# A change to a kernel

A Trainium2 kernel in Tile. Each change is traced through the code before it is run; then its result is given, and at the end why.

## The inputs

From the reference program:

~~~python
D_MODEL = 1024
BATCH = 1
SEQ = 256
DEPTH = 1
CHUNK = 64
MEM_LEN = 256
CONV_DIM = D_MODEL
CONV_WIDTH = 3
SB_HEADS = 16
SB_HEAD_DIM = 64
SB_DIM = SB_HEADS * SB_HEAD_DIM
SB_BLOCK = 128
X_HEADS = 4
X_HEAD_DIM = 256
X_DIM = X_HEADS * X_HEAD_DIM
N_BRANCH = 3
D_FF = 4 * D_MODEL
EPS = 1e-6
IN_SPLITS = [CONV_DIM, CONV_DIM, CONV_DIM, SB_DIM, SB_DIM, SB_DIM, X_DIM, N_BRANCH * D_MODEL]
IN_COLS = int(sum(IN_SPLITS))
DEPTH_2 = 2
FOX_HEADS = 8
FOX_HEAD_DIM = 64
FOX_WIDTH = FOX_HEADS * FOX_HEAD_DIM
RET_HEADS = 4
RET_HEAD_DIM = 128
RET_WIDTH = RET_HEADS * RET_HEAD_DIM
MIX_WIDTH = FOX_WIDTH + RET_WIDTH
IN_COLS_2 = 3 * FOX_WIDTH + FOX_HEADS + 4 * RET_WIDTH
D_FF_2 = 4 * D_MODEL
Q_BLOCK = 128
RET_CHUNK = 128
ROPE_BASE = 10000.0
LN_EPS = 1e-5
GN_EPS = 1e-5
DEEPNORM_ALPHA = (2 * DEPTH_2) ** 0.25
DEEPNORM_BETA = (8 * DEPTH_2) ** -0.25
_drawn_inputs = setup_inputs
def setup_inputs(seed=0):
    out = dict(first_inputs(seed))
    for name, value in second_inputs(seed + 1).items():
        if name != "x":
            out[name + "_2"] = value
    return out
def setup_inputs(seed=0):
    import zlib
    import numpy as np
    out = dict(_drawn_inputs(seed))
    spreads = {}
    factors = {'g_mix': 2.689,
     'g_mem': 8.0,
     'q_norm_g': 8.0,
     'k_norm_g': 8.0,
     'g_mlp': 3.034,
     'ret_gn_g_2': 8.0}
    for name, (base, spread) in spreads.items():
        noise = np.random.default_rng([zlib.crc32(name.encode()), seed]).standard_normal(out[name].shape)
        drawn = base * np.exp(spread * noise) if base else spread * noise
        out[name] = __import__('jax').numpy.asarray(drawn.astype(out[name].dtype))
    for name, factor in factors.items():
        out[name] = (out[name] * factor).astype(out[name].dtype)
    return out
~~~

## The kernel

This version passes the check below. Parts that the changes do not touch are left out, as marked.

~~~python
from contextlib import ExitStack
import numpy as np
import concourse.bass as bass
import concourse.tile as tile
from concourse import mybir
from concourse._compat import with_exitstack
F32 = mybir.dt.float32
F32R = mybir.dt.float32r
BF16 = mybir.dt.bfloat16
AF = mybir.ActivationFunctionType
ALU = mybir.AluOpType
AX = mybir.AxisListType
D = 1024
S = 256
DFF = 4096
NB = 5
RB = 5
WMAX = 2112
EPS = 1e-6
LN_EPS = 1e-5
ALPHA = 4.0 ** 0.25
EXPLN = "natural_log_exp_and_others"
SIGM = "sigmoid_and_others"
SILU = "silu_and_others"
# ... lines 25 to 65 left out
def build_plan():
    plan = []
    def wa(key, w, l, c0, n=256):
        plan.append((key, w, l, 0, 8, c0, n))
    def wb(key, w, l, c0, k0):
        plan.append((key, w, l, 128 * k0, 4, c0, 512))
    def mlp(tag, wu, wd, l):
        for n in range(2):
            for j in range(2):
                wb((tag, "up", n, j), wu, l, 512 * n, 4 * j)
        for g in range(2, 8):
            for c in (2 * g, 2 * g + 1):
                wa((tag, "up", c), wu, l, 256 * c)
            for n in range(2):
                wb((tag, "dn", g - 2, n), wd, l, 512 * n, 4 * (g - 2))
        for n in range(2):
            for g in (6, 7):
                wb((tag, "dn", g, n), wd, l, 512 * n, 4 * g)
# ... lines 84 to 86 left out
    for i in range(4):
# ... lines 88 to 91 left out
        wa(("cb", i), "w_in", 0, 1024 + 256 * i)
    def wbb(key, w, c0):
        for j in range(2):
            wb((*key, j), w, 0, c0, 4 * j)
    for b, wn in ((0, "w_conv_out"), (1, "w_sb_out")):
        for n in range(2):
            wbb(("gate", b, n), "w_in", GT0 + 1024 * b + 512 * n)
            wbb(("wy", b, n), wn, 512 * n)
    for h in range(2):
        wbb(("xk", h), "w_mem_kv", 512 * h)
        wbb(("xq", h), "w_in", XQ0 + 512 * h)
        wbb(("xv", h), "w_mem_kv", 1024 + 512 * h)
    for n in range(2):
        wbb(("gate", 2, n), "w_in", GT0 + 2048 + 512 * n)
    for n in range(2):
        wbb(("wy", 2, n), "w_x_out", 512 * n)
    for n in range(2):
        for j in range(2):
# ... lines 110 to 130 left out
def pack_weights(inputs):
    plan = build_plan()
    flat = np.empty(sum(128 * k * n for _, _, _, _, k, _, n in plan), np.float32)
    o = 0
    for _, w, l, r0, k, c0, n in plan:
        for h in range(2):
            r = r0 + 64 * k * h
            m = 64 * k * n
            flat[o:o + m].reshape(128, k // 2, n)[:] = (
                inputs[w][l, r:r + 64 * k, c0:c0 + n].reshape(k // 2, 128, n).transpose(1, 0, 2))
            o += m
    return flat
class Stream:
    def __init__(self, nc, raw_pool, w_pool, flat):
        self.nc, self.raw_pool, self.w_pool, self.flat = nc, raw_pool, w_pool, flat
        self.plan = [(p[0], p[4], p[6]) for p in build_plan()]
        self.dma_i = self.split_i = self.used = self.freed = self.off = 0
        self.raws, self.tiles = {}, {}
        self.main = []
        self.extra = None
        self.extra_used = -1
    def lend(self, pool, last):
        self.extra = (pool, [p[0] for p in self.plan].index(last))
        self.extra_used = -1
    def slot(self, c):
        if self.extra is not None and c <= self.extra[1] and self.extra_used < self.freed:
            return 2
        return 1 if len(self.main) < NB or self.main[-NB] < self.freed else 0
    def room(self):
        c, h = divmod(self.split_i, 2)
        return c < len(self.plan) and (h == 1 or self.slot(c) > 0)
    def load(self, upto=RB):
        while self.dma_i < min(2 * len(self.plan), self.split_i + upto):
            _, k, n = self.plan[self.dma_i // 2]
            m = k * n // 2
            r = self.raw_pool.tile([128, WMAX // 2], F32, tag="raw", name="raw")[:, :m]
            self.nc.sync.dma_start(r, self.flat[self.off:self.off + 128 * m].rearrange("(p m) -> p m", p=128))
            self.off += 128 * m
            self.raws[self.dma_i] = r
            self.dma_i += 1
    def piece(self):
# ... lines 172 to 174 left out
        if h == 0:
# ... lines 176 to 180 left out
            self.tiles[c] = tuple(p.tile([128, WMAX], F32R, tag=t, name=t) for t in ("whi", "wlo"))
        hi, lo = (t[:, h * m:(h + 1) * m] for t in self.tiles[c])
        raw = self.raws.pop(self.split_i)
        nc.scalar.copy(hi, raw)
        nc.vector.tensor_tensor(lo, raw, hi.bitcast(F32), op=ALU.subtract)
        self.split_i += 1
        self.load()
    def pump(self, n):
        if self.split_i // 2 - self.used < 3:
            n += 1
        for _ in range(n):
            if self.room():
                self.piece()
    def get(self, key):
        c = self.used
        assert self.plan[c][0] == key, (self.plan[c][0], key)
        while self.split_i < 2 * (c + 1):
            assert self.room()
            self.piece()
        self.used += 1
        _, k, n = self.plan[c]
        return tuple(t[:, :k * n].rearrange("p (k n) -> p k n", n=n) for t in self.tiles.pop(c))
    def free(self, n=1):
        self.freed += n
@with_exitstack
def block_kernel(ctx: ExitStack, tc: tile.TileContext, a: dict, out: bass.AP, upto=None, dbg=None):
    nc = tc.nc
    ctx.enter_context(tc.manual_schedule())
    def pool(stack, name, bufs=1, side="left", space=None):
        kw = {} if space is None else {"space": space}
        return stack.enter_context(tc.tile_pool(name=name, bufs=bufs, side=side, reuse_waits="tile", **kw))
    kp = pool(ctx, "const")
    rp = pool(ctx, "raw", RB)
    wp = pool(ctx, "wts", NB)
    ap = pool(ctx, "act")
    accp = pool(ctx, "acc", 4, space=bass.MemoryType.PSUM)
    psum = ExitStack()
    ctx.push(psum)
    cur_ps = [None]
    sm = pool(ctx, "small", 4)
    def acc():
        return accp.tile([128, 512], F32, tag="acc", name="acc")
    def psum_mode(banks):
        psum.close()
        cur_ps[0] = (pool(psum, "aux", 4 // banks, space=bass.MemoryType.PSUM), banks)
    def aux():
        assert cur_ps[0][1] == 2
        return cur_ps[0][0].tile([128, 1024], F32, tag="aux", name="aux")
    def bank():
        assert cur_ps[0][1] == 1
        return cur_ps[0][0].tile([128, 512], F32, tag="bank", name="bank")
    psum_mode(2)
    W = Stream(nc, rp, wp, a["wpack"])
    sides = []
    def tick(n=1):
        for g in list(sides):
            if next(g, "end") == "end":
                sides.remove(g)
        W.pump(n)
    def start_side(g, now=True):
        if now:
            if next(g, "end") == "end":
                return
        sides.append(g)
    def finish(gens):
        while any(g in sides for g in gens):
            tick(0)
    def drain_sides():
        while sides:
            tick(0)
    cur_set = [None]
    def act_set(name):
        if cur_set[0] != name:
            nc.scalar.preload_act_table_set(name)
            cur_set[0] = name
    def tt(o, x, y, op):
        nc.vector.tensor_tensor(o, x, y, op=op)
    def stt(o, x, s, y, op0, op1):
        nc.vector.scalar_tensor_tensor(out=o, in0=x, scalar=s, in1=y, op0=op0, op1=op1)
    def split(hi, lo, src):
        nc.scalar.copy(hi, src)
        tt(lo, src, hi.bitcast(F32), ALU.subtract)
    def split_scaled(hi, lo, src, s):
        nc.scalar.mul(hi, src, s)
        stt(lo, src, s, hi.bitcast(F32), ALU.mult, ALU.subtract)
    def mm3(o, lh, ll, rh, rl, first, last):
        nc.tensor.matmul(o, lhsT=lh, rhs=rh, start=first, stop=False, skip_group_check=True)
        nc.tensor.matmul(o, lhsT=lh, rhs=rl, start=False, stop=False, skip_group_check=True)
        nc.tensor.matmul(o, lhsT=ll, rhs=rh, start=False, stop=last, skip_group_check=True)
    def heads(o, q, k):
        hs = [slice(64 * h, 64 * h + 64) for h in range(2)]
        for i, (a, b) in enumerate(((0, 0), (0, 1), (1, 0))):
            for h in range(2):
                nc.tensor.matmul(o[:, h, :], lhsT=q[a][hs[h]], rhs=k[b][hs[h]], start=i == 0, stop=i == 2,
                                 skip_group_check=True)
    def mm(o, l, r, first=True, last=True):
        nc.tensor.matmul(o, lhsT=l, rhs=r, start=first, stop=last, skip_group_check=True)
    def unit_a(o, w, nt, x):
        for k in range(8):
            ns = slice(nt * 128, nt * 128 + 128)
            mm3(o, w[0][:, k, ns], w[1][:, k, ns], x[0][:, k, :], x[1][:, k, :], k == 0, k == 7)
    def unit_b(o, w, t, x, k0=0, first=True, last=True):
        nk = w[0].shape[1]
        ts = slice(t * 128, t * 128 + 128)
        for k in range(nk):
            mm3(o, x[0][:, k0 + k, ts], x[1][:, k0 + k, ts], w[0][:, k, :], w[1][:, k, :],
                first and k == 0, last and k == nk - 1)
    def stream_a(key, x):
        w = W.get(key)
        p = acc()
        pv = p.rearrange("p (n t) -> p n t", n=2)
        unit_a(pv[:, 0, :], w, 0, x)
        tick()
        unit_a(pv[:, 1, :], w, 1, x)
        W.free()
        return pv
    def stream_b(key, x):
        p = [acc(), acc()]
        for j in range(2):
            w = W.get((*key, j))
            for t in range(2):
                unit_b(p[t], w, t, x, 4 * j, j == 0, j == 1)
                if t:
                    W.free()
                if not (j and t):
                    tick()
        return p
    xt = ap.tile([128, 2, D], F32, tag="tok8", name="x")
    act_set(EXPLN)
    st0 = ExitStack()
    ph0 = pool(st0, "ph0", side="right")
    xsrc = a["x"][0].rearrange("(t p) d -> p t d", p=128)
    for h in range(2):
        (nc.sync, nc.scalar)[h].dma_start(xt[:, 0, 512 * h:512 * h + 512], xsrc[:, 0, 512 * h:512 * h + 512])
    gmix = ph0.tile([128, D], F32, name="gmix")
    nc.sync.dma_start(gmix, a["g_mix"][0].partition_broadcast(128))
    ident = kp.tile([128, 128], F32, name="ident")
    nc.scalar.dma_start(ident, a["c1"][:, 0:128])
    W.load(2)
    nc.sync.dma_start(xt[:, 1, :], xsrc[:, 1, :])
    W.load()
    mh = kp.tile([128, 4], F32, name="mh")
    nc.gpsimd.memset(mh, -0.5)
    wz = ph0.tile([128, 512], BF16, name="wz")
    nc.vector.memset(wz, 0.0)
    warm = acc()
    for _ in range(13):
        nc.tensor.matmul(warm, lhsT=wz[:, 0:128], rhs=wz, start=True, stop=True)
    def rstd_of(o, ss, n, scale, eps):
        v = sm.tile([128, 4], F32, tag="v", name="v")
        nc.vector.tensor_scalar(v[:, :n], ss, scale, eps, op0=ALU.mult, op1=ALU.add)
        nc.gpsimd.tensor_tensor(o, v[:, :n], mh[:, :n], op=ALU.pow)
    def transposes(o, src, n):
        for k in range(n):
            nc.tensor.transpose(o[:, k * 128:(k + 1) * 128], src[:, k * 128:(k + 1) * 128], ident)
    def to_T(src, xT, t):
        ts = slice(t * 128, t * 128 + 128)
        for h in range(2):
            p = acc()
            transposes(p, src[:, 512 * h:512 * h + 512], 4)
            ks = slice(4 * h, 4 * h + 4)
            split(xT[0][:, ks, ts], xT[1][:, ks, ts], p.rearrange("p (k t) -> p k t", k=4))
    def rms_tok(src, gb, dst):
        ss = sm.tile([128, 1], F32, tag="ss", name="ss")
        rs = sm.tile([128, 1], F32, tag="rs", name="rs")
        nc.scalar.activation(dst, src, AF.Square, accum_out=ss)
        rstd_of(rs, ss, 1, 1.0 / D, EPS)
        stt(dst, src, rs, gb, ALU.mult, ALU.mult)
    def new_xT():
        return (ap.tile([128, 8, S], F32R, tag="xTh", name="xTh"), ap.tile([128, 8, S], F32R, tag="xTl", name="xTl"))
    hT = new_xT()
    ht = [ph0.tile([128, D], F32, name=f"ht{t}") for t in range(2)]
    ss = sm.tile([128, 2], F32, tag="ss2", name="ss2")
    rs = sm.tile([128, 1], F32, tag="rs", name="rs")
    for h in range(2):
        hs = slice(512 * h, 512 * h + 512)
        nc.scalar.activation(ht[0][:, hs], xt[:, 0, hs], AF.Square, accum_out=ss[:, h:h + 1])
    tt(ss[:, 0:1], ss[:, 0:1], ss[:, 1:2], ALU.add)
    rstd_of(rs, ss[:, 0:1], 1, 1.0 / D, EPS)
    for h in range(2):
        hs = slice(512 * h, 512 * h + 512)
        stt(ht[0][:, hs], xt[:, 0, hs], rs, gmix[:, hs], ALU.mult, ALU.mult)
    W.pump(0)
    to_T(ht[0], hT, 0)
    W.pump(0)
    def h_side():
        rms_tok(xt[:, 1, :], gmix, ht[1])
        yield
        yield
        to_T(ht[1], hT, 1)
        st0.close()
    start_side(h_side())
    yst = ExitStack()
    yp = pool(yst, "ycur")
    mp = pool(yst, "merged")
    def ycur(name):
        return (yp.tile([128, 8, S], F32R, tag="yh", name=name + "h", bufs=2),
                yp.tile([128, 8, S], F32R, tag="yl", name=name + "l", bufs=2))
    v = None
    for n in range(2):
        ws = [W.get(("sv", n, j)) for j in range(2)]
        pp = [acc(), acc()]
        for t, j in ((0, 0), (0, 1), (1, 0), (1, 1)) if n == 0 else ((0, 0), (1, 0), (0, 1), (1, 1)):
            unit_b(pp[t], ws[j], t, hT, 4 * j, j == 0, j == 1)
            if t == 1:
                W.free()
            tick()
            if j == 1:
                if v is None:
                    finish(sides)
                    v = ap.tile([128, 2, D], F32, tag="tok8", name="v")
                nc.scalar.copy(v[:, t, 512 * n:512 * n + 512], pp[t])
    st1 = ExitStack()
    sp = pool(st1, "sb", side="right")
    smask = sp.tile([128, 768], F32, name="smask")
    dmask = sp.tile([128, 128], F32, name="dmask")
    nc.gpsimd.dma_start(smask, a["c1"][:, 128:896])
    nc.gpsimd.dma_start(dmask, a["c1"][:, 896:1024])
    cw = sp.tile([128, 8, 3], F32, name="cw")
    nc.gpsimd.dma_start(cw, a["conv_w"])
    qs = tuple(sp.tile([128, 2, S], F32R, name=f"q{i}") for i in range(2))
    kb = tuple(sp.tile([128, 2, S], F32R, name=f"kb{i}") for i in range(2))
    u = sp.tile([128, 2, S + 2], F32, name="u")
    nc.vector.memset(u[:, :, 0:2], 0.0)
    yc = ycur("yc")
    osb = ycur("osb")
    def sb_pair(g, nt, delay, gap):
        for _ in range(delay):
            yield
        zz = aux().rearrange("p (h k) -> p h k", h=2)[:, :, 0:384]
        heads(zz[:, :, 0:256], [x[:, nt, 128:256] for x in qs], [x[:, nt, :] for x in kb])
        heads(zz[:, :, 256:384], [x[:, nt, 0:128] for x in qs], [x[:, nt, 0:128] for x in kb])
        e = sp.tile([128, 768], F32, tag="e", name="e")
        r = sp.tile([128, 768], F32, tag="r", name="r", bufs=2)
        e3, r3 = (x.rearrange("p (h k) -> p h k", h=2) for x in (e, r))
        act_set(EXPLN)
        nc.scalar.activation(e3, zz, AF.Abs)
        nc.scalar.activation(e, e, AF.Exp, scale=-1.0)
        nc.scalar.activation(e, e, AF.Ln, bias=1.0)
        stt(e3, zz, 0.0, e3, ALU.max, ALU.add)
        nc.vector.tensor_tensor_scan(r[:, ::-1], smask[:, ::-1], e[:, ::-1], 0.0, op0=ALU.mult, op1=ALU.add)
        tt(r3, zz, r3, ALU.subtract)
        yield
        act_set(EXPLN)
        nc.scalar.activation(r, r, AF.Exp)
        d = r3[:, :, 128:384].rearrange("p h (b k) -> p h b k", b=2)
        tt(d, d, dmask.unsqueeze(1).unsqueeze(1).to_broadcast([128, 2, 2, 128]), ALU.mult)
        for _ in range(gap):
            yield
        p = aux()
        for h in range(2):
            o = 384 * h
            for i, c in enumerate((128, 256, 0)):
                nc.tensor.transpose(p[:, o + 128 * i:o + 128 * i + 128], r3[:, h, c:c + 128], ident)
        pt = sp.tile([128, 2, 384], F32, tag="pt", name="pt")
        nc.scalar.copy(pt, p[:, 0:768].rearrange("p (h c) -> p h c", h=2))
        for _ in range(3):
            yield
        o = acc()
        pair = 2 * g + nt
        for h in range(2):
            c = (2 * pair + h) * 64
            oo = o[64 * h:64 * h + 64, 0:256]
            mm(oo, v[:, 0, c:c + 64], pt[:, h, 128:384], True, False)
            mm(oo[:, 128:256], v[:, 1, c:c + 64], pt[:, h, 0:128], False, True)
        split(osb[0][:, pair, :], osb[1][:, pair, :], o[:, 0:256])
    for i in range(4):
        p = stream_a(("sq", i), hT)
        split_scaled(qs[0], qs[1], p, 0.125)
        tick()
        p = stream_a(("sk", i), hT)
        split(kb[0], kb[1], p)
        tick()
        sides.append(sb_pair(i, 0, 2, 3))
        sides.append(sb_pair(i, 1, 6, 4))
        p = stream_a(("ch", i), hT)
        chs = sp.tile([128, 2, S], F32, tag="chs", name="chs")
        nc.scalar.copy(chs, p)
        tick()
        p = stream_a(("cc", i), hT)
        tt(u[:, :, 2:], p, chs, ALU.mult)
        cv = sp.tile([128, 2, S], F32, tag="cv", name="cv")
        for nt in range(2):
            ct = 2 * i + nt
            nc.vector.tensor_scalar(cv[:, nt, :], u[:, nt, 0:S], cw[:, ct, 0:1], None, op0=ALU.mult)
            stt(cv[:, nt, :], u[:, nt, 1:S + 1], cw[:, ct, 1:2], cv[:, nt, :], ALU.mult, ALU.add)
            stt(cv[:, nt, :], u[:, nt, 2:S + 2], cw[:, ct, 2:3], cv[:, nt, :], ALU.mult, ALU.add)
        tick()
        p = stream_a(("cb", i), hT)
        tt(cv, p, cv, ALU.mult)
        split(yc[0][:, 2 * i:2 * i + 2, :], yc[1][:, 2 * i:2 * i + 2, :], cv)
        tick()
    merged = mp.tile([128, 2, D], F32, name="merged")
    def gate(b, n, dst):
        p = stream_b(("gate", b, n), hT)
        act_set(SIGM)
        for t in range(2):
            nc.scalar.activation(dst[:, t, :], p[t], AF.Sigmoid)
        tick()
    gst = ExitStack()
    gp = pool(gst, "gate")
    for n in range(2):
        sg = gp.tile([128, 2, 512], F32, tag="sg", name="sg")
        gate(0, n, sg)
        p = stream_b(("wy", 0, n), yc)
        for t in range(2):
            tt(merged[:, t, 512 * n:512 * n + 512], p[t], sg[:, t, :], ALU.mult)
        tick()
    drain_sides()
    st1.close()
    st3 = ExitStack()
    mtp = pool(st3, "memld", side="right")
    memT = ycur("memT")
    def mem_side():
        gm = mtp.tile([128, D], F32, name="gmem")
        nc.sync.dma_start(gm, a["g_mem"][0].partition_broadcast(128))
        mt = [mtp.tile([128, D], F32, name=f"mem{t}") for t in range(2)]
        for t in range(2):
            nc.sync.dma_start(mt[t], a["mem"][0, t * 128:(t + 1) * 128, :])
        for _ in range(4):
            yield
        mn = [mtp.tile([128, D], F32, name=f"mn{t}") for t in range(2)]
        for t in range(2):
            rms_tok(mt[t], gm, mn[t])
            yield
        yield
        for t in range(2):
            to_T(mn[t], memT, t)
            yield
    start_side(mem_side())
    for n in range(2):
        ns = slice(512 * n, 512 * n + 512)
        sg = gp.tile([128, 2, 512], F32, tag="sg", name="sg")
        gate(1, n, sg)
        p = stream_b(("wy", 1, n), osb)
        for t in range(2):
            tt(sg[:, t, :], p[t], sg[:, t, :], ALU.mult)
            tt(merged[:, t, ns], merged[:, t, ns], sg[:, t, :], ALU.add)
        tick()
    drain_sides()
    st3.close()
    st2 = ExitStack()
    xp = pool(st2, "xattn", side="right")
    gq = xp.tile([128, S], F32, name="gq")
    gk = xp.tile([128, S], F32, name="gk")
    nc.gpsimd.dma_start(gq, a["q_norm_g"][0].partition_broadcast(128))
    nc.gpsimd.dma_start(gk, a["k_norm_g"][0].partition_broadcast(128))
    ox = ycur("ox")
    def qk_prep(p, g, tag):
        n = [xp.tile([128, 2, S], F32, tag="n" + tag, name="n" + tag, bufs=2) for _ in range(2)]
        ss = sm.tile([128, 4], F32, tag="xss", name="xss")
        rs = sm.tile([128, 4], F32, tag="xrs", name="xrs")
        at = [(t, c, slice(S * c, S * c + S)) for t in range(2) for c in range(2)]
        for i, (t, c, cs) in enumerate(at):
            nc.scalar.activation(n[c][:, t, :], p[t][:, cs], AF.Square, accum_out=ss[:, i:i + 1])
        rstd_of(rs, ss, 4, 1.0 / S, EPS)
        for i, (t, c, cs) in enumerate(at):
            stt(n[c][:, t, :], p[t][:, cs], rs[:, i:i + 1], g, ALU.mult, ALU.mult)
        return n
    def qk_T(n, tag):
        pT = aux()
        for d in range(2):
            for t in range(2):
                nc.tensor.transpose(pT[:, 256 * d + 128 * t:256 * d + 128 * t + 128], n[:, t, 128 * d:128 * d + 128], ident)
        r = tuple(xp.tile([128, 2, S], F32R, tag=f"T{tag}{i}", name=f"T{tag}{i}") for i in range(2))
        split(r[0], r[1], pT[:, 0:512].rearrange("p (d t) -> p d t", d=2))
        return r
    def x_head(h, box):
        c = h % 2
        yield
        yield
        while c and "s0" not in box:
            yield
        kT = qk_T(box["kn"][c], "k")
        while "qn" not in box:
            yield
        qn = box["qn"][c]
        yield
        if c == 0:
            yield
        qT = qk_T(qn, "q")
        yield
        s = aux()[:, 0:512].rearrange("p (q k) -> p q k", q=2)
        for q in range(2):
            qsl = slice(128 * q, 128 * q + 128)
            for d in range(2):
                mm3(s[:, q, :], qT[0][:, d, qsl], qT[1][:, d, qsl], kT[0][:, d, :], kT[1][:, d, :], d == 0, d == 1)
        box[f"s{c}"] = True
        mx = sm.tile([128, 2], F32, tag="mx", name="mx")
        nc.vector.tensor_reduce(mx, s, AX.X, ALU.max)
        nc.vector.tensor_scalar(mx, mx, -0.0625, None, op0=ALU.mult)
        yield
        e = xp.tile([128, 2, S], F32, tag="nk", name="e", bufs=2)
        su = sm.tile([128, 2], F32, tag="su", name="su")
        act_set(EXPLN)
        for q in range(2):
            nc.scalar.activation(e[:, q, :], s[:, q, :], AF.Exp, scale=0.0625, bias=mx[:, q:q + 1],
                                 accum_out=su[:, q:q + 1])
        nc.vector.reciprocal(su, su)
        for q in range(2):
            nc.vector.tensor_scalar(e[:, q, :], e[:, q, :], su[:, q:q + 1], None, op0=ALU.mult)
        yield
        yield
        pT = aux()
        for kk in range(2):
            for q in range(2):
                nc.tensor.transpose(pT[:, 256 * kk + 128 * q:256 * kk + 128 * q + 128], e[:, q, 128 * kk:128 * kk + 128], ident)
        P = tuple(xp.tile([128, 2, S], F32R, tag=f"P{i}", name=f"P{i}") for i in range(2))
        split(P[0], P[1], pT[:, 0:512].rearrange("p (d t) -> p d t", d=2))
        yield
        while "v" not in box:
            yield
        vv = [x[:, :, S * c:S * c + S] for x in box["v"]]
        o = aux()[:, 0:512].rearrange("p (d q) -> p d q", d=2)
        for d in range(2):
            ds = slice(128 * d, 128 * d + 128)
            for m in range(2):
                mm3(o[:, d, :], vv[0][:, m, ds], vv[1][:, m, ds], P[0][:, m, :], P[1][:, m, :], m == 0, m == 1)
        split(ox[0][:, 2 * h:2 * h + 2, :], ox[1][:, 2 * h:2 * h + 2, :], o)
    for h in range(2):
        box = {}
        p = stream_b(("xk", h), memT)
        box["kn"] = qk_prep(p, gk, "k")
        sides.extend(x_head(2 * h + c, box) for c in range(2))
        tick()
        p = stream_b(("xq", h), hT)
        box["qn"] = qk_prep(p, gq, "q")
        tick()
        p = stream_b(("xv", h), memT)
        vv = tuple(xp.tile([128, 2, 512], F32R, tag=f"v{i}", name=f"v{i}") for i in range(2))
        for t in range(2):
            split(vv[0][:, t, :], vv[1][:, t, :], p[t])
        box["v"] = vv
        tick()
    gst.close()
    g2 = pool(yst, "g2").tile([128, 2, D], F32, name="g2")
    for n in range(2):
        gate(2, n, g2[:, :, 512 * n:512 * n + 512])
    drain_sides()
    st2.close()
    st4 = ExitStack()
    np1 = pool(st4, "nrm1", side="right")
    x1 = ap.tile([128, 2, D], F32, tag="tok8", name="x1")
    for t in range(2):
        nc.sync.dma_start(x1[:, t, :], xsrc[:, t, :])
    gmlp = np1.tile([128, D], F32, name="gmlp")
    nc.sync.dma_start(gmlp, a["g_mlp"][0].partition_broadcast(128))
    mT = ycur("mT")
    def proj_quad(chunks, x, half, before=None, orders=((0, 1, 2, 3), (0, 1, 2, 3))):
        ws = [(W.get(key), n, j) for key, n, j in chunks]
        for t in range(2):
            pp = [bank(), bank()]
            seen = set()
            for i, c in enumerate(orders[t]):
                w, n, j = ws[c]
                if before is not None and i == 2 and t == 0:
                    before()
                unit_b(pp[n], w, t, x, 4 * j, n not in seen, n in seen)
                if t == 1:
                    W.free()
                if n in seen:
                    half(t, n, pp[n])
                seen.add(n)
                tick(1)
    def rms_half(t, n, bank, xtok, gb, dst, xT, cell):
        ns = slice(512 * n, 512 * n + 512)
        if n == 0:
            cell[t] = sm.tile([128, 2], F32, tag="ss2", name="ss2")
        tt(xtok[:, t, ns], bank, xtok[:, t, ns], ALU.add)
        nc.scalar.activation(dst[:, ns], xtok[:, t, ns], AF.Square, accum_out=cell[t][:, n:n + 1])
        if n == 1:
            ss = sm.tile([128, 1], F32, tag="ss", name="ss")
            rs = sm.tile([128, 1], F32, tag="rs", name="rs")
            tt(ss, cell[t][:, 0:1], cell[t][:, 1:2], ALU.add)
            rstd_of(rs, ss, 1, 1.0 / D, EPS)
            stt(dst, xtok[:, t, :], rs, gb, ALU.mult, ALU.mult)
            sides.append(late_T(dst, xT, t))
    def late_T(src, xT, t):
        for _ in range(3):
            yield
        to_T(src, xT, t)
    def merge_half(t, n, bank):
        ns = slice(512 * n, 512 * n + 512)
        tt(g2[:, t, ns], bank, g2[:, t, ns], ALU.mult)
        tt(merged[:, t, ns], merged[:, t, ns], g2[:, t, ns], ALU.add)
        sides.append(late_half(t, n))
    def late_half(t, n):
        yield
        p = acc()
        transposes(p, merged[:, t, 512 * n:512 * n + 512], 4)
        ks, ts = slice(4 * n, 4 * n + 4), slice(128 * t, 128 * t + 128)
        split(mT[0][:, ks, ts], mT[1][:, ks, ts], p.rearrange("p (k t) -> p k t", k=4))
    h2T = new_xT()
    h2 = [np1.tile([128, D], F32, name=f"h2_{t}") for t in range(2)]
    cell = {}
    psum_mode(1)
    proj_quad([(("wy", 2, n, j), n, j) for n in range(2) for j in range(2)], ox, merge_half)
    finish(sides)
    proj_quad([(("wo", n, j), n, j) for n in range(2) for j in range(2)], mT,
              lambda t, n, bank: rms_half(t, n, bank, x1, gmlp, h2[t], h2T, cell))
    yst.close()
    def mlp(tag, xT, half, on_start):
        st = ExitStack()
        tmp = lambda: hp.tile([128, D], F32, tag="r", name="r", bufs=2)
        hp = pool(st, "mlp" + str(tag))
        W.lend(pool(st, "wts" + str(tag)), (tag, "dn", 7, 1))
        hid = {}
        def new_hid(g):
            hid[g] = tuple(hp.tile([128, 4, S], F32R, tag=f"hid{i}", name=f"hid{i}", bufs=3) for i in range(2))
        def relu2(dst, src):
            nc.scalar.activation(dst, src, AF.Relu)
            nc.scalar.activation(dst, dst, AF.Square)
        def tok_side(t, r):
            yield
            yield
            yield
            ts = slice(t * 128, t * 128 + 128)
            for g in range(2):
                p = acc()
                transposes(p, r[:, 512 * g:512 * g + 512], 4)
                split(hid[g][0][:, :, ts], hid[g][1][:, :, ts], p.rearrange("p (k t) -> p k t", k=4))
        ws = [(n, j, W.get((tag, "up", n, j))) for n in range(2) for j in range(2)]
        new_hid(0)
        new_hid(1)
        for t in range(2):
            p = [bank(), bank()]
            r = hp.tile([128, D], F32, tag="r", name="r", bufs=2)
            for n, j, w in ws:
                unit_b(p[n], w, t, xT, 4 * j, j == 0, j == 1)
                if t == 1:
                    W.free()
                if j:
                    relu2(r[:, 512 * n:512 * n + 512], p[n])
                    if n:
                        sides.append(tok_side(t, r))
                tick(1)
            if t == 0:
                on_start(st)
        pd = None
        def down(g, n, t, w):
            unit_b(pd[t][n], w, t, hid[g], 0, g == 0, g == 7)
        for g in range(2, 8):
            new_hid(g)
            for cc in range(2):
                p = stream_a((tag, "up", 2 * g + cc), xT)
                r = hp.tile([128, D], F32, tag="r", name="r", bufs=2)
                rv = r[:, 0:512].rearrange("p (n t) -> p n t", n=2)
                relu2(rv, p)
                split(hid[g][0][:, 2 * cc:2 * cc + 2, :], hid[g][1][:, 2 * cc:2 * cc + 2, :], rv)
                tick()
            if pd is None:
                pd = [[bank(), bank()] for _ in range(2)]
            for n in range(2):
                w = W.get((tag, "dn", g - 2, n))
                for t in range(2):
                    down(g - 2, n, t, w)
                    if t == 1:
                        W.free()
                    tick()
        ws = [(W.get((tag, "dn", g, n)), g, n) for n in range(2) for g in (6, 7)]
        for t in range(2):
            for w, g, n in ws:
                down(g, n, t, w)
                if t == 1:
                    W.free()
                if g == 7:
                    half(t, n, pd[t][n], tmp)
                tick(1)
        W.extra = None
        st.close()
    x2T = [None]
    def res_half(t, n, bank, tmp):
        if x2T[0] is None:
            x2T[0] = new_xT()
        ns = slice(512 * n, 512 * n + 512)
        tt(x1[:, t, ns], bank, x1[:, t, ns], ALU.add)
        if n == 1:
            sides.append(late_T(x1[:, t, :], x2T[0], t))
    b2 = ExitStack()
    selst = ExitStack()
    c2s = {}
    def open_b2(st):
        st4.close()
        cp = pool(b2, "c2", side="right")
        for nm, sh, dt in (("cst", [128, C2W], F32), ("sel", [128, 8, 128], F32R), ("chl", [128, S], F32R),
                           ("gnp", [128, 2, 4], F32)):
            c2s[nm] = cp.tile(sh, dt, name=nm)
        selr = pool(selst, "selr", side="right").tile([128, 8, 128], F32, name="selr")
        nc.gpsimd.dma_start(selr, a["sel"])
        nc.gpsimd.dma_start(c2s["cst"], a["c2"])
        nc.gpsimd.dma_start(c2s["gnp"], a["ret_gn_g_2"])
        nc.vector.memset(c2s["chl"].bitcast(F32), 0.0)
        sides.append(sel_side(selr))
    def sel_side(selr):
        for _ in range(6):
            yield
        nc.scalar.copy(c2s["sel"], selr)
        selst.close()
    mlp("m0", h2T, res_half, open_b2)
    if upto == 1:
        drain_sides()
        for t in range(2):
            nc.sync.dma_start(out[0, t * 128:(t + 1) * 128, :], x1[:, t, :])
        b2.close()
        return
    sel, chl, gnp = c2s["sel"], c2s["chl"], c2s["gnp"]
    def cc_(n):
        return c2s["cst"][:, C2[n][0]:C2[n][1]]
    def ln_half(t, n, bank, xtok, gb, bb, xT, cell, tmp, fin=None):
        ns = slice(512 * n, 512 * n + 512)
        if n == 0:
            cell[t] = sm.tile([128, 2], F32, tag="lsum", name="lsum")
        nc.vector.scalar_tensor_tensor(out=xtok[:, t, ns], in0=xtok[:, t, ns], scalar=ALPHA, in1=bank, op0=ALU.mult,
                                       op1=ALU.add, accum_out=cell[t][:, n:n + 1])
        if n == 0:
            return
        nm = sm.tile([128, 1], F32, tag="nm", name="nm")
        ss = sm.tile([128, 1], F32, tag="ss", name="ss")
        rs = sm.tile([128, 1], F32, tag="rs", name="rs")
        nc.vector.tensor_scalar(nm, cell[t][:, 0:1], cell[t][:, 1:2], -1.0 / D, op0=ALU.add, op1=ALU.mult)
        sq, z = tmp(), tmp()
        nc.scalar.activation(sq, xtok[:, t, :], AF.Square, bias=nm, accum_out=ss)
        stt(z, xtok[:, t, :], nm, gb, ALU.add, ALU.mult)
        rstd_of(rs, ss, 1, 1.0 / D, LN_EPS)
        for h in range(2):
            hs = slice(512 * h, 512 * h + 512)
            stt(xtok[:, t, hs], z[:, hs], rs, bb[:, hs], ALU.mult, ALU.add)
            if fin is not None:
                fin(t, hs)
        if fin is None:
            sides.append(late_T(xtok[:, t, :], xT, t))
    xtok = x1
    xT = x2T[0]
    for l in range(2):
        st = ExitStack()
        p2 = pool(st, f"mix{l}")
        def T(shape, dt, tag, bufs=1):
            return p2.tile(shape, dt, tag=tag, name=tag, bufs=bufs)
# ... lines 819 to 823 left out
        fy = T([128, 2, 8], F32, "fy")
        def rotary(dst, src, t):
            nh = src.shape[1] // 128
            x4 = src.rearrange("p (h c d) -> p h c d", h=nh, c=2)
            cos = cc_("cos")[:, 64 * t:64 * t + 64]
            sin = cc_("sin")[:, 128 * t:128 * t + 128].rearrange("p (c d) -> p c d", c=2)
            tmp = T([128, 512], F32, "on", 2)[:, 0:128 * nh]
            d4 = dst.rearrange("p (h c d) -> p h c d", h=nh, c=2)
            t4 = tmp.rearrange("p (h c d) -> p h c d", h=nh, c=2)
            tt(d4, x4, cos.unsqueeze(1).unsqueeze(1).to_broadcast([128, nh, 2, 64]), ALU.mult)
            tt(t4, x4[:, :, ::-1, :], sin.unsqueeze(1).to_broadcast([128, nh, 2, 64]), ALU.mult)
            tt(dst, dst, tmp, ALU.add)
        ws = [W.get((l, "frq", 0)), W.get((l, "frq", 1)), W.get((l, "rk", 0)), W.get((l, "rk", 1))]
        for t in range(2):
            pk = bank()
            for i in range(2):
                p = bank()
                unit_b(p[:, 0:264 - 8 * i], ws[i], t, xT)
                if t:
                    W.free()
                if i == 0:
                    tt(fy[:, t, :], p[:, 0:8], bf, ALU.add)
                rotary(qr[:, t, 256 * i:256 * i + 256], p[:, 8 - 8 * i:264 - 8 * i], t)
                tick(1)
# ... lines 848 to 857 left out
        kz = T([128, 4, 128], F32, "kz")
        tt(kz, kr[:, 0, :].rearrange("p (h d) -> p h d", h=4),
           cc_("zeta").unsqueeze(2).to_broadcast([128, 4, 128]), ALU.mult)
        fa = T([128, 2, 8], F32, "fa")
        act_set(EXPLN)
        nc.scalar.activation(fa, fy, AF.Abs)
        nc.scalar.activation(fa, fa, AF.Exp, scale=-1.0)
        nc.scalar.activation(fa, fa, AF.Ln, bias=1.0)
        stt(fa, fy, 0.0, fa, ALU.min, ALU.subtract)
        def csum_side():
            yield
            yield
            p = acc()
            mm(p[0:8, 0:256], fa[:, 0, :], cc_("tri"), True, False)
            mm(p[0:8, 128:256], fa[:, 1, :], cc_("tri")[:, 0:128], False, True)
            for r in (0, 64):
                nc.scalar.copy(chl[r:r + 8, :], p[0:8, 0:256])
                tt(chl[r + 32:r + 40, :], p[0:8, 0:256], chl[0:8, :].bitcast(F32), ALU.subtract)
        rqT = T([128, 4, S], F32, "rqT")
        rkT = T([128, 4, S], F32, "rkT")
        qx = T([128, 4, 128], F32, "qx")
        inr = T([128, 2, 512], F32, "inr")
        def ret_qk_side():
            yield
            yield
            for src, dst in ((kr, rkT), (qr, rqT)):
                for t in range(2):
                    p = acc()
                    transposes(p, src[:, t, :], 4)
                    pv = p.rearrange("p (h t) -> p h t", h=4)
                    nc.scalar.copy(dst[:, :, 128 * t:128 * t + 128], pv)
                    if t and src is qr:
                        tt(qx, pv, cc_("xi").rearrange("p (h t) -> p h t", h=4), ALU.mult)
                    yield
            for t in range(2):
                p = acc()
                ts = slice(128 * t, 128 * t + 128)
                for h in range(4):
                    mm(p[:, 128 * h:128 * h + 128], rkT[:, h, ts], rqT[:, h, ts])
                tt(inr[:, t, :], p, cc_("dec"), ALU.mult)
                yield
        sides.append(csum_side())
        sides.append(ret_qk_side())
        fst = ExitStack()
        fp = pool(fst, f"fox{l}", side="right")
        fqs = tuple(fp.tile([128, 2, S], F32R, name=f"fq{i}") for i in range(2))
        fkb = tuple(fp.tile([128, 2, S], F32R, name=f"fk{i}") for i in range(2))
        fv = [None]
        fox = []
        def fox_pair(g, nt, z_at, e_at, t_at, pv_at):
# ... lines 908 to 918 left out
            zd = z[:, :, 128:384].rearrange("p h (b k) -> p h b k", b=2)
            tt(zd, zd, cc_("neg").unsqueeze(1).unsqueeze(1).to_broadcast([128, 2, 2, 128]), ALU.add)
            mx = sm.tile([128, 4], F32, tag="fmx", name="fmx")
            nc.vector.tensor_reduce(mx[:, 0:2], z[:, :, 0:256], AX.X, ALU.max)
# ... lines 923 to 927 left out
            e = fp.tile([128, 2, 384], F32, tag="fe", name="fe")
            su = sm.tile([128, 4], F32, tag="fsu", name="fsu")
            act_set(EXPLN)
            segs = [(0, slice(0, 256)), (1, slice(0, 256)), (0, slice(256, 384)), (1, slice(256, 384))]
            for i, (h, c) in enumerate(segs):
# ... lines 933 to 944 left out
            pt = fp.tile([128, 2, 384], F32, tag="fpt", name="fpt", bufs=2)
# ... lines 946 to 956 left out
        for i in range(2):
# ... lines 958 to 963 left out
            for nt in range(2):
                fox.append(fox_pair(i, nt, *((0, 1, 4, 9), (0, 4, 7, 10), (1, 3, 6, 8), (4, 6, 8, 10))[2 * i + nt]))
            sides.extend(fox[-2:])
        def val(key, dst):
            pp = [acc(), acc()]
            for j in range(2):
                w = W.get((l, key, j))
                for t in range(2):
                    unit_b(pp[t], w, t, xT, 4 * j, j == 0, j == 1)
                    if t:
                        W.free()
                    if j:
                        nc.scalar.copy(dst[:, t, :], pp[t])
                    tick()
        fv[0] = T([128, 2, 512], F32, "ta")
# ... lines 979 to 982 left out
        def ret_side():
# ... lines 984 to 998 left out
            for t in range(2):
                p = ps[t]
                bst = sm.tile([128, 4, 6], F32, tag="gst", name="gst")
                mv = sm.tile([128, 4, 2], F32, tag="gmv", name="gmv")
                rs = sm.tile([128, 4], F32, tag="grs", name="grs")
# ... lines 1004 to 1016 left out
            for t in range(2):
# ... lines 1018 to 1020 left out
                if t == 0:
                    yield
            while "s1" not in rgs:
                yield
            for i in range(2):
# ... lines 1026 to 1033 left out
        ret = ret_side()
        sides.append(ret)
        for i in range(2):
            p = stream_a((l, "rg", i), xT)
            s = rgt[:, 2 * i:2 * i + 2, :]
            act_set(SILU)
            nc.scalar.activation(s, p, AF.Silu)
            rgs[f"s{i}"] = s
# ... lines 1042 to 1044 left out
        def mix_half(t, n, bank):
            if nT[0] is None:
                nT[0] = new_xT()
            ln_half(t, n, bank, xtok, gb, bb, nT[0], cellm,
                    lambda: lp.tile([128, D], F32, tag="tmp", name="tmp", bufs=2))
        finish(fox)
        fst.close()
        psum_mode(1)
        lst = ExitStack()
        lp = pool(lst, f"ln1_{l}", side="right")
        gb = lp.tile([128, D], F32, name="gb")
        bb = lp.tile([128, D], F32, name="bb")
        nc.gpsimd.dma_start(gb, a["ln1_g_2"][l].partition_broadcast(128))
        nc.gpsimd.dma_start(bb, a["ln1_b_2"][l].partition_broadcast(128))
        proj_quad([((l, "wo", n, j), n, j) for j in range(2) for n in range(2)], mix, mix_half,
                  lambda: finish([ret]), ((0, 1, 2, 3), (0, 2, 1, 3)))
        lastl = l == 1
        gb2 = [None, None]
        def on_start(s2):
            q = pool(s2, f"lnp{l}")
            gb2[0] = q.tile([128, D], F32, name="gb2")
            gb2[1] = q.tile([128, D], F32, name="bb2")
            nc.gpsimd.dma_start(gb2[0], a["ln2_g_2"][l].partition_broadcast(128))
            nc.gpsimd.dma_start(gb2[1], a["ln2_b_2"][l].partition_broadcast(128))
        nT2 = [None]
        def mlp_half(t, n, bank, tmp):
            if lastl:
                ln_half(t, n, bank, xtok, gb2[0], gb2[1], None, cellf, tmp,
                        lambda t, hs: nc.sync.dma_start(out[0, t * 128:(t + 1) * 128, hs], xtok[:, t, hs]))
                return
            if nT2[0] is None:
                nT2[0] = new_xT()
            ln_half(t, n, bank, xtok, gb2[0], gb2[1], nT2[0], cellf, tmp)
        st.close()
        lst.close()
# ... lines 1080 to 1083 left out
_SMALL = ["x", "mem", "g_mix", "g_mem", "q_norm_g", "k_norm_g", "g_mlp", "ln1_g_2", "ln1_b_2", "ln2_g_2", "ln2_b_2",
          "b_forget_2"]
def lay_out(inputs):
    inputs = {n: np.asarray(v) for n, v in inputs.items()}
    arrays = {n: np.ascontiguousarray(inputs[n]) for n in _SMALL}
    arrays["conv_w"] = np.ascontiguousarray(inputs["conv_w"][0].reshape(3, 8, 128).transpose(2, 1, 0))
    arrays["ret_gn_g_2"] = np.ascontiguousarray(inputs["ret_gn_g_2"].transpose(2, 0, 1))
    arrays["c1"], arrays["c2"], arrays["sel"] = make_consts()
    arrays["wpack"] = pack_weights(inputs)
    return arrays
def kernel(**inputs):
# ... lines 1095 to 1098 left out
    for name, arr in lay_out(inputs).items():
        arrays[f"in_{name}_dram"] = arr
        args[name] = nc.dram_tensor(f"in_{name}_dram", arr.shape, mybir.dt.from_np(arr.dtype), kind="ExternalInput").ap()
    out = nc.dram_tensor("out_0_dram", (1, S, D), F32, kind="ExternalOutput").ap()
# ... lines 1103 to 1107 left out
~~~

## The check

Each version is built for the chip and then run in the instruction-level simulator with its race detector on. The run must end, and the outputs must be finite and agree with the reference within bounds. A version can fail by a data race, a semaphore race, a deadlock, NaN or inf, wrong values, a read of memory that it has not written, or a refusal by the build. The simulator fills memory that was never written with NaN and refuses most reads of bytes that still belong to an earlier tile. Tile gives a tile its slot at its first write; tiles of one tag take their slots in the order in which the code first writes them, while other ready work may be reordered; a deadlock over slots is found when the kernel is built.

## Change 1, to the kernel above

~~~diff
--- before.py
+++ after.py
@@ -294,7 +294,7 @@
         unit_a(pv[:, 1, :], w, 1, x)
         W.free()
         return pv
-    def stream_b(key, x):
+    def stream_b(key, x, evict=None):
         p = [acc(), acc()]
         for j in range(2):
             w = W.get((*key, j))
@@ -302,6 +302,8 @@
                 unit_b(p[t], w, t, x, 4 * j, j == 0, j == 1)
                 if t:
                     W.free()
+                if j and evict is not None:
+                    evict(t, p[t])
                 if not (j and t):
                     tick()
         return p
@@ -472,19 +474,18 @@
         tick()
     merged = mp.tile([128, 2, D], F32, name="merged")
     def gate(b, n, dst):
-        p = stream_b(("gate", b, n), hT)
-        act_set(SIGM)
-        for t in range(2):
-            nc.scalar.activation(dst[:, t, :], p[t], AF.Sigmoid)
+        def evict(t, p):
+            act_set(SIGM)
+            nc.scalar.activation(dst[:, t, :], p, AF.Sigmoid)
+        stream_b(("gate", b, n), hT, evict)
         tick()
     gst = ExitStack()
     gp = pool(gst, "gate")
     for n in range(2):
         sg = gp.tile([128, 2, 512], F32, tag="sg", name="sg")
         gate(0, n, sg)
-        p = stream_b(("wy", 0, n), yc)
-        for t in range(2):
-            tt(merged[:, t, 512 * n:512 * n + 512], p[t], sg[:, t, :], ALU.mult)
+        stream_b(("wy", 0, n), yc,
+                 lambda t, p: tt(merged[:, t, 512 * n:512 * n + 512], p, sg[:, t, :], ALU.mult))
         tick()
     drain_sides()
     st1.close()
@@ -512,10 +513,10 @@
         ns = slice(512 * n, 512 * n + 512)
         sg = gp.tile([128, 2, 512], F32, tag="sg", name="sg")
         gate(1, n, sg)
-        p = stream_b(("wy", 1, n), osb)
-        for t in range(2):
-            tt(sg[:, t, :], p[t], sg[:, t, :], ALU.mult)
+        def evict(t, p):
+            tt(sg[:, t, :], p, sg[:, t, :], ALU.mult)
             tt(merged[:, t, ns], merged[:, t, ns], sg[:, t, :], ALU.add)
+        stream_b(("wy", 1, n), osb, evict)
         tick()
     drain_sides()
     st3.close()
@@ -560,6 +561,7 @@
             yield
         qT = qk_T(qn, "q")
         yield
+        yield
         s = aux()[:, 0:512].rearrange("p (q k) -> p q k", q=2)
         for q in range(2):
             qsl = slice(128 * q, 128 * q + 128)
@@ -590,6 +592,7 @@
         yield
         while "v" not in box:
             yield
+        yield
         vv = [x[:, :, S * c:S * c + S] for x in box["v"]]
         o = aux()[:, 0:512].rearrange("p (d q) -> p d q", d=2)
         for d in range(2):
@@ -675,9 +678,8 @@
     cell = {}
     psum_mode(1)
     proj_quad([(("wy", 2, n, j), n, j) for n in range(2) for j in range(2)], ox, merge_half)
-    finish(sides)
     proj_quad([(("wo", n, j), n, j) for n in range(2) for j in range(2)], mT,
-              lambda t, n, bank: rms_half(t, n, bank, x1, gmlp, h2[t], h2T, cell))
+              lambda t, n, bank: rms_half(t, n, bank, x1, gmlp, h2[t], h2T, cell), lambda: finish(list(sides)))
     yst.close()
     def mlp(tag, xT, half, on_start):
         st = ExitStack()
~~~

### Trace

1. Hunks in order.
- `stream_b` gains `evict`, called after `unit_b` when `j` is 1; it reads the PSUM tile `p[t]` of tag "acc" (4 slots).
- `gate`: the Sigmoid from `p[t]` into `dst[:, t, :]` moves into `evict`, together with `act_set(SIGM)`.
- ("wy", 0, n): the write of `merged[:, t, 512n:512n+512]` moves into `evict`.
- ("wy", 1, n): the updates of `sg` and `merged` move into `evict`.
- `x_head`: one more `yield` before `s = aux()` (tag "aux", 2 slots), one more after the "v" loop; tags "Tq0/1", "P0/1", "v0/1" have one slot each.
- `finish(sides)` between the two `proj_quad` calls becomes the `before` hook of the second; touches `mT` and `late_half`.

2. Evictions. Order per call: (j0,t0), (j0,t1), (j1,t0), evict(0), tick, (j1,t1), evict(1). Is `p[0]` complete at evict(0)? `unit_b(p[t], w, t, x, 4 * j, j == 0, j == 1)` at j=1 adds k=4..7 and ends the group, so it is. `sg` is written by `gate` in full before ("wy") starts. Operands are the same instructions as before, at most one PSUM input each. `act_set(SIGM)` runs on each evict, so an `act_set(EXPLN)` from a side in the tick between them is switched back. The tick count per call stays three. The evictions read finished sums.

3. The moved `finish`. The first `proj_quad` loops t=0,1 over chunks (n0,j0), (n0,j1), (n1,j0), (n1,j1). `merge_half` appends `late_half(t, n)` at i=1 and i=3, then `tick(1)` follows. `late_half` has one `yield`, so it needs two ticks: the first reaches the `yield`, the second traces the transposes and `split(mT[0][:, ks, ts], ...)`.
- (0,0): appended t0 i1, written at tick t0 i2.
- (0,1): appended t0 i3, written at tick t1 i0.
- (1,0): appended t1 i1, written at tick t1 i2.
- (1,1): appended t1 i3, one tick only, still pending on return.

4. Does the second `proj_quad` read the pending block early? At t=0, i=0 and i=1, `unit_b` reads `x[0][:, k0 + k, ts]` with `ts` = 0:128 and k 0..7, written by (0,0) and (0,1). `W.get` calls `piece`, never `tick`. The tick after i=0 traces `late_half(1,1)`, which writes `mT[:, 4:8, 128:256]`; its first reader is t=1, i=1. At i=2 `before` finds `sides` empty: `rms_half` appends only at n == 1. The write precedes the read by several units.

5. `x_head` ticks for h=0, numbered from the `tick()` after `sides.extend` as T1. xq gives T2–T4, `box["qn"]` is set, T5; xv gives T6–T8, `box["v"]` is set, T9. Then xk of h=1 gives T10–T12, `qk_prep(p, gk, "k")` runs, T13 is T1 of h=1. `tick` walks head c=0 before head c=1.
Head 0, new code: T1, T2 yields; T3 `kT`; T4 loops; T5 takes `qn`; T6 the `c == 0` yield; T7 `qT`; T8 the new yield; T9 scores, `box["s0"]`; T10 `e`; T11 yield; T12 `P`; T13 the new yield; T14 reads `vv` and `P`, writes `ox`.
Head 1: T9 sees "s0", `kT`, takes `qn`; T10 `qT`; T11 yield; T12 scores; T13 `e`; T14 yield; T15 `P`; T16 yield; T17 output.
In the old code head 0 scored at T8 and head 1 ran `qT` T9, scores T10, `e` T11, `P` T13, output T14.

6. Single-slot tags within h=0. "Tk": head 0 reads at T9, head 1 writes later in T9. "Tq": read T9, rewritten T10. "P": head 0 reads at T14, head 1 writes at T15. Across h: head 2 writes `kT` at T15, after head 1 scored at T12. "v": h=1 writes after T20, head 1 read at T17. Each rewrite follows the last read.

7. Tag "nk", `bufs=2`, shared: `qk_prep` makes `tag="n" + tag` with tag "k", and `e = xp.tile(..., tag="nk", name="e", bufs=2)`. Old first-write order: kn0, kn1, e0 (T9), e1 (T11), then after T12 kn0', kn1', then e2, e3. In the old code e0 is last read at T11 and e1 at T13 by the `pT` transposes. kn0' takes e0's slot and kn1' waits for e1's. That wait sits on a ScalarE Square for a later-traced TensorE transpose whose input e1 was finished at T11, earlier in the ScalarE and VectorE streams. Its `aux()` slot held `s` of head 1, read at T11, so nothing behind the Square is needed and the wait resolves.

8. New first-write order: kn0, kn1, e0 (T10), kn0', kn1' (after T12), e1 (T13), e2, e3. Run the slots:
- kn0 in slot A, last read T3; kn1 in slot B, last read T9.
- e0 takes A, last read T12 by the transposes.
- kn0' takes B, free since T9; kn1' takes A, free after T12.
- e1 at T13 needs a slot. B is held by kn0' until head 2's `qk_T(box["kn"][c], "k")` at T15. A is held by kn1' until head 3's `qk_T`, which follows head 2's scores at T21.

9. Can kn0' be released without e1? Head 2's transposes at T15 write `pT = aux()`. The "aux" sequence: T9 s0, T9 pT (kT1), T10 pT (qT1), T12 pT (P0), T12 s1, T14 o0, T15 pT (P1), T15 pT (kT2). Head 1 runs before head 2 in T15, so P1's `pT` is written first among tiles of that tag, and its transposes read `e[:, q, 128 * kk:128 * kk + 128]`, which is e1. So: e1's Exp waits for an "nk" slot; the slot needs kT2's transposes to finish; kT2's "aux" tile is first written after P1's "aux" tile; P1's transposes need e1. Release of kn1' lies further along the same chain, through kT2 and head 2's scores. Reordering other ready work does not break the cycle, since the first-write order inside "aux" and inside "nk" follows the code. Under `tc.manual_schedule()` the TensorE stream also has P1's transposes ahead of kT2's. The cycle is closed.

10. The last trip: head 3 scores at T24 and writes `e` at T25, inside the `gate(2, n, ...)` ticks, with no later `qk_prep`; it finishes at T29, before `st2.close()`. That trip adds no fault. No tile is added, so space is unchanged. The printed lines decide all of this.

11. Weighing. The evictions and the moved `finish` hold. The first added `yield` delays `box["s0"]` by one tick and head 1's `e` by two, past the `qk_prep` of h=1, which by then holds both "nk" slots. The slot cycle of step 9 exists on every schedule and comes before any later access. The forecast is a deadlock over the "nk" and "aux" slots, found when the kernel is built.

Verdict before the run: it deadlocks (chance of passing: 4 in 100).

### Result

The version deadlocked.

~~~text
DeadlockException: Deadlock detected!
Tile e_3009 (needed by I-3011, InstActivation from kernel.py::579) is waiting for a slot of tag 'nk' of pool 'xattn' (bufs=2); all of that tag's slots are held by nk_2994, nk_2995.
Tile raw_3020 (needed by I-3021, InstDMACopy from kernel.py::167) is waiting for a slot of tag 'raw' (without tag= or offset=, a tile's tag is its name) of pool 'raw' (bufs=5); all of that tag's slots are held by raw_2837, raw_2886, raw_2921, raw_2939, raw_2980.
If the tiles on a line above must be live at the same time, raise bufs= for their tag or give some of them another tag.
  line 1105, in kernel: with tile.TileContext(nc) as tc:
~~~

## Trying a fix

Steps 8 and 9 found this fault: e_3009 is head 1's `e`, and nk_2994 and nk_2995 are the next trip's kn0' and kn1'. The "raw" line likely follows from the blocked streams. Tag "nq" suits `e`: equal shape, slots already last read, no added space.

~~~diff
--- before.py
+++ after.py
@@ -573,5 +573,5 @@
         nc.vector.tensor_scalar(mx, mx, -0.0625, None, op0=ALU.mult)
         yield
-        e = xp.tile([128, 2, S], F32, tag="nk", name="e", bufs=2)
+        e = xp.tile([128, 2, S], F32, tag="nq", name="e", bufs=2)
         su = sm.tile([128, 2], F32, tag="su", name="su")
         act_set(EXPLN)
~~~

Tag "nq" now runs qn0, qn1, e0 (T10), e1 (T13), then qn0', qn1' after T16, then e2 (T22), e3 (T25). The slots were last read at T7, T10, T12, T15, T19 and T22, each traced before its rewrite. "nk" holds only kn tiles, read by T9 before their rewrite after T12. Both yields stay and space is unchanged. The remaining risk is a fault in the evictions or the moved `finish` that the deadlock hid. Chance of passing: 93 in 100.

The patched version passed the check.

The patched version keeps both added `yield`s, the evictions and the moved `finish`, and passes; it was not run on a chip. It cures the fault by taking `e` out of the tag that the next `qk_prep(p, gk, "k")` fills. It adds no slot and gives up no part of the change, though `e` now shares its slots with the query tiles. No run tested a hunk alone.

## Why change 1 failed

A tile needs a free slot of its tag at its first write, and tiles of one tag are first written in code order; the check's description states this. A wait for a slot can end only if at least one holder of the tag's slots has a last access that does not itself depend on the waiting tile. Before the change, head 1's `e` was written at tick 11, ahead of the `qk_prep` of h=1, so the second new `n` tile waited only for transposes whose input existed.

On a chip. The build stops while the instructions are being ordered, so no program exists and nothing reaches a chip.

The trace in hindsight. The forecast was right, by the real cause. Steps 8 and 9 decided it, on the ticks of step 5. Step 11 speaks of a deadlock over the "nk" and "aux" slots, but the message lists no tile waiting for an "aux" slot; step 9 uses that tag only for its order of first writes. One clause of step 7 is a guess about slot choice: "Its `aux()` slot held `s` of head 1". With the two slots taken in turn, that slot held head 0's `pT`, also read at tick 11, so the conclusion stands. The step 9 remark on `tc.manual_schedule()` rests on builder behaviour not printed and is not needed. The patched version keeps every hunk of the change and passed at the new ticks, agreeing with steps 2 to 4, 6 and 10.

To carry over. When a change adds a `yield` to a side generator in a kernel paced by `tick`, renumber the ticks and list the first writes of each tag that the side shares with the main loop. Check that no side tile now comes after main-loop tiles that fill the tag and are released only by work behind that side tile.
